# A change to a kernel

A Trainium2 kernel in raw Bass. Each change is traced through the code before it is run; then its result is given, and at the end why.

## The inputs

From the reference program:

~~~python
D_MODEL = 1024
BATCH = 1
SEQ = 256
DEPTH = 2
GRID_W = 64
CTX_LEN = 256
HEAD_DIM = 64
ROPE_BASE = 10000.0
EPS = 1e-6
NEG_INF = -1e30
Q_BLOCK = 128
MLA_HEADS = 8
MLA_NOPE = 64
MLA_ROPE = 32
MLA_V = 64
MLA_Q_RANK = 256
MLA_KV_RANK = 128
MLA_IN = MLA_Q_RANK + MLA_KV_RANK + MLA_ROPE
NA_HEADS = 8
NA_KR_MAX = 8
NA_KC = 16
NA_CB = 16
NA_KB = 2 * NA_KC
SWA_HEADS = 16
SWA_KV_HEADS = 2
SWA_WINDOW = 128
SWA_BLOCK = 128
D_FF = (-(-8 * D_MODEL // 3) + 255) // 256 * 256
EVEN_IN = MLA_IN + 3 * NA_HEADS * HEAD_DIM
EVEN_OUT = MLA_HEADS * MLA_V + NA_HEADS * HEAD_DIM
ODD_IN = (SWA_HEADS + 2 * SWA_KV_HEADS) * HEAD_DIM
ODD_OUT = SWA_HEADS * HEAD_DIM
N_EVEN = (DEPTH + 1) // 2
N_ODD = DEPTH // 2
GROUP_WIDTH = D_MODEL // 4
N_GROUPS = 5
MIX_WIDTH = N_GROUPS * GROUP_WIDTH
POOL_WINDOWS = (2, 4, 8, 16)
POOL_CH = GROUP_WIDTH // len(POOL_WINDOWS)
CONV_WIDTH = 31
SHORT_CONV_WIDTH = 3
DIFF_HEADS = 4
DIFF_HEAD_DIM = GROUP_WIDTH // (2 * DIFF_HEADS)
MEM_HEADS = 4
def setup_inputs(seed=0):
    out = dict(first_inputs(seed))
    for name, value in second_inputs(seed + 1).items():
        if name != "x":
            out[name + "_2"] = value
    return out
def setup_inputs(seed=0):
    import zlib
    import numpy as np
    out = dict(_drawn_inputs(seed))
    spreads = {}
    factors = {'mla_q_norm': 8.0,
     'mla_kv_norm': 8.0,
     'na_rel_bias': 8.0,
     'swa_sinks': 8.0,
     'conv_ln_g_2': 5.105,
     'conv_ln_b_2': 5.705,
     'diff_qk_norm_2': 6.627,
     'diff_subln_2': 6.081,
     'mem_norm_2': 4.293,
     'mem_qk_norm_2': 3.991,
     'group_norm_2': 2.784,
     'norm_ffn_2': 7.885}
    for name, (base, spread) in spreads.items():
        noise = np.random.default_rng([zlib.crc32(name.encode()), seed]).standard_normal(out[name].shape)
        drawn = base * np.exp(spread * noise) if base else spread * noise
        out[name] = jnp.asarray(drawn.astype(out[name].dtype))
    for name, factor in factors.items():
        out[name] = (out[name] * factor).astype(out[name].dtype)
    return out
~~~

## The kernel

This version passes the check below. Parts that the changes do not touch are left out, as marked.

~~~python
from contextlib import ExitStack, contextmanager
import numpy as np
import concourse.bass as bass
from concourse import mybir
F32 = mybir.dt.float32
F32R = mybir.dt.float32r
U32 = mybir.dt.uint32
ACT = mybir.ActivationFunctionType
ALU = mybir.AluOpType
AX = mybir.AxisListType
P = 128
D = 1024
DC = D // P
LAT = 256
CTX = 256
TOK = LAT + CTX
EPS = 1e-6
NEG = -1e30
# ... lines 19 to 25 stand in the diff
MLA_H = 8
NA_H = 8
SWA_PAIRS = 8
GW = 256
PEER_H = 8
NKEY = 128
TOPK = 16
class Queue:
    def __init__(self, eng, sem):
        self.eng, self.sem, self.n, self.base = eng, sem, 0, 0
    def __call__(self, ins):
        ins.then_inc(self.sem, 1)
        self.n += 1
        return (self.sem, self.base + self.n)
    def wait(self, *tokens):
        for t in tokens:
            if t is not None:
                self.eng.wait_ge(t[0], t[1])
    def last(self):
        return (self.sem, self.base + self.n)
    def begin(self, i, per):
        self.start, self.per, self.i = self.n, per, i
        self.base, self.n = i * per + self.start, 0
    def before(self, k):
        assert self.start + k > self.per, (self.start, k, self.per)
        return (self.sem, self.i * self.per + (self.start - self.per + k))
    def end(self, passes):
        assert self.n == self.per, (self.n, self.per)
        self.base, self.n = 0, self.start + passes * self.per
class Ring:
    AHEAD, READY0, FREED0 = 3, 2, 1
    def __init__(self, nc, raw, hi, lo, sems, total):
        self.nc, self.raw, self.hi, self.lo, self.total = nc, raw, hi, lo, total
        self.loaded, self.rounded, self.ready, self.freed = sems
        self.units = self.taken = self.split_n = 0
        self.base_u = self.base_h = 0
        self.looping = False
    def load(self, src):
        k = self.units
        self.units += 1
        s = k % NSLOT
        m = 2 * (k - NSLOT) + 1
        self.nc.sync.wait_ge(self.ready[m % 4], self.base_h + (m // 4 + 1 + self.READY0))
        width = int(np.prod(src.shape[1:]))
        dst = self.raw[:, s, 0:width]
        if len(src.shape) == 3:
            dst = dst.rearrange("p (c n) -> p c n", c=src.shape[1])
        self.nc.sync.dma_start(dst, src).then_inc(self.loaded[s], 16)
    def split(self):
# ... lines 75 to 81 left out
        self.nc.scalar.wait_ge(self.freed[x], self.base_h + (m // 4 + self.FREED0))
        self.nc.scalar.activation(self.hi[:, x, :], raw, ACT.Copy).then_inc(self.rounded[x], 1)
        self.nc.vector.wait_ge(self.rounded[x], self.base_h + (m // 4 + 1))
        self.nc.vector.tensor_tensor(self.lo[:, x, :], raw, self.hi[:, x, :], ALU.subtract)\
            .then_inc(self.ready[x], 1)
    def take(self):
        m = self.taken
        self.nc.tensor.wait_ge(self.ready[m % 4], self.base_h + (m // 4 + 1 + self.READY0))
        return self.hi[:, m % 4, :], self.lo[:, m % 4, :]
    def free(self, ins):
        m = self.taken
        self.taken += 1
        ins.then_inc(self.freed[m % 4], 1)
# ... lines 95 to 100 stand in the diff
        self.base_u, self.base_h = i * (per // NSLOT), i * (per // 2)
    def end(self, passes):
        assert self.units == self.start + self.per and 2 * self.units == self.taken
        self.units = self.start + passes * self.per
        self.taken = 2 * self.units
        self.split_n = self.taken + self.AHEAD
        self.base_u = self.base_h = 0
        self.looping = False
def build(nc, io, stop=None):
    ctx = ExitStack()
    counter = [0]
    def sem(name):
        return ctx.enter_context(nc.semaphore(name))
    def sb(scope, name, shape, dt=F32):
        counter[0] += 1
        return scope.enter_context(nc.sbuf_tensor(f"{name}_{counter[0]}", shape, dt))
    with ctx:
        pe = Queue(nc.tensor, sem("pe_done"))
        dve = Queue(nc.vector, sem("dve_done"))
        act = Queue(nc.scalar, sem("act_done"))
        pool = Queue(nc.gpsimd, sem("pool_done"))
        queues = (pe, dve, act, pool)
        bank = [ctx.enter_context(nc.psum_tensor(f"bank{b}", [P, 512], F32)) for b in range(8)]
        hT = sb(ctx, "hT", [P, DC, TOK])
        raw = sb(ctx, "raw", [P, NSLOT, SLOT])
# ... lines 126 to 129 left out
        ident, group32, group64, swap8, swap16 = (cmat[:, j, :] for j in range(5))
        gvec = sb(ctx, "gvec", [P, 8 + 2 * 113])
        eps = sb(ctx, "eps", [P, 1])
        stats = sb(ctx, "stats", [P, 2, 20])
        block1 = ctx.enter_context(ExitStack())
        modT = sb(block1, "modT", [P, 96, 2])
        ring = Ring(nc, raw, w_hi, w_lo,
                    [[sem(f"{name}{x}") for x in range(4)] for name in ("loaded", "rounded", "ready", "freed")],
                    2 * UNITS)
        def join():
            for q in queues:
                q.wait(*(o.last() for o in queues if o.n))
        @contextmanager
        def loop(passes, units, **per):
            join()
            used = [(q, per.get(n, 0)) for q, n in ((pe, "pe"), (dve, "dve"), (act, "act"), (pool, "pool"))]
# ... lines 146 to 156 stand in the diff
            for dst, src in pairs:
                nc.scalar.dma_start(dst, src).then_inc(s, 16)
            return (s, 16 * len(pairs))
        got_x = fetch("x", (hT[:], io["h0"]), (cmat[:], io["cmat"]), (gvec[:], io["gvec"]))
        dve(nc.vector.memset(ones[:], 1.0))
        dve(nc.vector.memset(eps[:], EPS))
        for q in queues:
            q.wait(got_x)
        join()
        for x in range(4):
            nc.tensor.matmul(bank[7][:, 0:2], ones[:], ones[:, 0:2], start=True, stop=True).then_inc(ring.freed[x], 1)
            for n in range(ring.READY0):
                at = x * ring.READY0 + n
                nc.vector.memset(stats[:, 0, at:at + 1], 0.0).then_inc(ring.ready[x], 1)
        for x in range(4):
            dve.wait((ring.ready[x], ring.READY0))
        for _ in range(ring.AHEAD):
            ring.split()
        with ExitStack() as scope:
# ... lines 176 to 181 left out
            got = fetch("c", (cT[:], io["cT"]), (modb[:], io["mod_b"]), (pair_sum[:], io["pair_sum"]))
            act.wait(got)
            dve.wait(got)
            t = act(nc.scalar.activation(silu_c[:], cT[:], ACT.Silu))
            act.wait(t)
            t = act(nc.scalar.activation(parts[:, :, 0:2], silu_c[:], ACT.Copy))
            dve.wait(t)
            dve(nc.vector.tensor_tensor(parts[:, :, 2:4], silu_c[:], parts[:, :, 0:2], ALU.subtract))
            for _ in range(8):
                pe.wait(dve.last())
                pe(nc.tensor.matmul(bank[7][:, 0:2], ones[:], ones[:, 0:2], start=True, stop=True))
            with loop(12, 8, pe=8, dve=2, act=2) as i:
                for half in range(2):
# ... lines 195 to 197 left out
                    pe.wait(act.before(half + 1))
                    for c in range(DC):
                        hi, lo = ring.take()
                        nc.tensor.matmul(out[0:4, :], parts[:, c, :], hi, start=(c == 0), stop=False)
                        full = ring.free(nc.tensor.matmul(out[0:4, :], parts[:, c, :], lo, start=False,
                                                          stop=(c == DC - 1)))
                    act.wait(full, pe.before(4 * half + 4))
                    filled = act(nc.scalar.activation(row[:, half, :], out[0:4, :], ACT.Copy))
                    pe.wait(filled, dve.before(half + 1))
# ... lines 207 to 212 left out
                    at = bass.ds(i * 8 + 4 * half, 4)
# ... lines 214 to 224 left out
        def flat(ap):
            return ap.rearrange("p a b -> p (a b)")
# ... lines 227 to 230 left out
        def inv_rms(sets, scope, banks=(7,)):
# ... lines 232 to 238 left out
            read, at, n, spans = [], 0, 0, []
# ... lines 240 to 266 left out
            for (span, width, ng, group, _), t in zip(spans, rooted):
# ... lines 268 to 282 left out
                last = pe(m)
            return out, last
        def scale_rows(dst, src, gain, inv, ready):
            dve.wait(ready)
            return dve(nc.vector.scalar_tensor_tensor(out=dst, in0=src, scalar=gain, in1=inv,
                                                      op0=ALU.mult, op1=ALU.mult))
        def norms(items, banks=(7,)):
            with ExitStack() as scope:
                inv, ready = inv_rms([(src, width, group) for _, src, _, width, group, _ in items], scope, banks)
                jobs = [(dst[c], src[c], gain[c], inv[n], pairs and pairs[c])
                        for n, (dst, src, gain, _, _, pairs) in enumerate(items) for c in range(len(src))]
                rounded = {}
                for n in range(len(jobs) + 2):
                    if n < len(jobs):
                        dst, src, gain, r, pair = jobs[n]
                        t = scale_rows(dst, src, gain, r, ready)
                        if pair is not None:
                            act.wait(t)
                            rounded[n] = act(nc.scalar.activation(pair[0], dst, ACT.Copy))
                    if n - 2 in rounded:
                        dst, _, _, _, pair = jobs[n - 2]
                        dve.wait(rounded[n - 2])
                        dve(nc.vector.tensor_tensor(pair[1], dst, pair[0], ALU.subtract))
                join()
        def columns(gains, n):
            return [gains[:, c:c + 1] for c in range(n)]
        def split_to(pair, src, full):
            hi, lo = pair
            act.wait(full)
            t = act(nc.scalar.activation(hi, src, ACT.Copy))
            dve.wait(t)
            return dve(nc.vector.tensor_tensor(lo, src, hi, ALU.subtract))
        def modulate(l, first, lo, width):
            with ExitStack() as scope:
                tmp = sb(scope, "tmp", [P, DC, width])
# ... lines 318 to 324 left out
                for n_, item in enumerate(work + [None, None]):
                    if item is not None:
                        token[n_] = scaled(*item)
                        c, at, n, v = item
# ... lines 329 to 331 left out
                    if n_ >= 2:
                        c, at, n, v = work[n_ - 2]
# ... lines 334 to 339 left out
        def product(out, cuts, x, width):
            c, total = 0, sum(cuts)
            for n in cuts:
                for part in (min(n, 4), n - 4):
                    assert part > 0
                    hi, lo = ring.take()
                    for j in range(part):
                        w = slice(j * P, (j + 1) * P)
                        x_hi, x_lo = x(c)
                        nc.tensor.matmul(out[:, 0:width], hi[:, w], x_hi, start=(c == 0), stop=False)
                        nc.tensor.matmul(out[:, 0:width], hi[:, w], x_lo, start=False, stop=False)
                        mm = nc.tensor.matmul(out[:, 0:width], lo[:, w], x_hi, start=False, stop=(c == total - 1))
                        c += 1
                    full = ring.free(mm)
            return full
        def load_tile(w, tile, cuts):
            c = 0
            for n in cuts:
                if isinstance(tile, int):
                    src = w[tile, :, c:c + n, :]
                else:
                    src = w[bass.ds(tile, 1), :, c:c + n, :].rearrange("a p c n -> (a p) c n")
                ring.load(src)
                c += n
        def short_projection(w, tiles, cuts, x, width, finish):
            freed = [None] * 4
            for n, t in enumerate(tiles):
                load_tile(w, t, cuts)
                pe.wait(freed[n % 4])
                full = product(bank[n % 4], cuts, x, width)
                freed[n % 4] = finish(t, bank[n % 4], full)
        def residual_projection(w, cuts, x, width, lo, gain):
            segs = [(0, CTX, 1), (CTX, LAT, 0)] if lo == 0 else [(CTX, LAT, 0)]
            ns = len(segs)
            with loop(2, 4 * len(cuts), dve=4 * ns) as i:
                for t in range(4):
                    load_tile(w, i * 4 + t, cuts)
                    pe.wait(dve.before(ns * (t + 1)))
                    full = product(bank[t], cuts, x, width)
                    dve.wait(full)
# ... lines 380 to 388 left out
        def small_products(w, tiles, chunks, x, width, finish):
            freed = [None] * 4
            for t in range(tiles):
                pe.wait(freed[t % 4])
# ... lines 393 to 404 left out
        def rope(x, tiles, width, swap, cos, sin, tmp):
            freed = [None, None]
            for n, t in enumerate(tiles):
                pe.wait(freed[n % 2])
# ... lines 409 to 415 left out
        def attention(groups, span, scale, prob, turned, stats, filler=iter(()), fill=0):
# ... lines 417 to 452 left out
            def weigh(g):
                grp, b = groups[g], g % 2
                dve.wait(act.last())
                if grp["sink"] is not None:
                    t = dve(nc.vector.tensor_tensor(den[:, b, :], den[:, b, :], extra[:, b, :], ALU.add))
                    dve.wait(t)
                t = dve(nc.vector.reciprocal(rec[:, b, :], den[:, b, :]))
                dve.wait(t)
                if grp["combine"] is not None:
                    act.wait(t)
                    firsts = [act(nc.scalar.activation(prob[:, b, r, 0:grp["keys"][r]], prob[:, b, r, 0:grp["keys"][r]],
                                                       ACT.Copy, scale=rec[:, b, r:r + 1])) for r in range(2)]
                    t = dve(nc.vector.tensor_scalar(rec[:, b, 2:4], rec[:, b, 2:4], grp["combine"], None,
                                                    ALU.mult))
                    dve.wait(t)
                    for r in range(2):
                        n = grp["keys"][r]
                        dve.wait(firsts[r])
                        w = dve(nc.vector.scalar_tensor_tensor(
                            out=prob[:, b, r, 0:n], in0=prob[:, b, 2 + r, 0:n],
                            scalar=rec[:, b, 2 + r:3 + r], in1=prob[:, b, r, 0:n],
                            op0=ALU.mult, op1=ALU.add))
                    weighed[g] = [w]
                    return
                act.wait(t)
                out = []
                for r in range(4):
                    n = grp["keys"][r]
                    p = prob[:, b, r, 0:n]
                    if r % 2:
                        out.append(act(nc.scalar.activation(p, p, ACT.Copy, scale=rec[:, b, r:r + 1])))
                    else:
                        out.append(dve(nc.vector.tensor_scalar(p, p, rec[:, b, r:r + 1], None, ALU.mult)))
                weighed[g] = out
            def turn(g, st):
                grp, b = groups[g], g % 2
                rows = 2 if grp["combine"] is not None else 4
# ... lines 490 to 539 left out
        def plain_copy(q, dst, src):
            if q is dve:
                return dve(nc.vector.tensor_copy(dst, src))
            return act(nc.scalar.activation(dst, src, ACT.Copy))
        def evacuate_to(place):
            def finish(t, psum, full):
                dst = place(t)
                q = dve if t % 2 else act
                q.wait(full)
                return plain_copy(q, dst, psum[:, 0:dst.shape[-1]])
            return finish
        def ffn(l, lo, width):
            modulate(l, 3, lo, width)
            with ExitStack() as scope:
# ... lines 554 to 557 left out
                with loop(FC // 2, 4, act=4, dve=4) as i:
                    for t in range(2):
                        ready = []
                        for kind in range(2):
                            load_tile(io[f"w_gate_up{l}"], i * 4 + (2 * t + kind), [DC])
                            pe.wait(dve.before(2 * t + 1))
                            ready.append(product(bank[2 * t + kind], [DC], lambda c: split_a(c, lo, width), width))
                        act.wait(ready[0], dve.before(2 * t + 1))
                        s = act(nc.scalar.activation(gate[:, t, :], bank[2 * t][:, 0:width], ACT.Silu))
                        dve.wait(ready[1], s, dve.before(2 * t + 2))
# ... lines 568 to 573 left out
        def dump(name, ap):
            s = sem("dump")
# ... lines 576 to 578 left out
            act.eng.dma_start(io[name], ap).then_inc(s, 16)
            act.eng.wait_ge(s, 16)
        modulate(0, 0, 0, TOK)
        with ExitStack() as scope:
# ... lines 583 to 587 left out
            with ExitStack() as mla:
# ... lines 589 to 599 left out
                with ExitStack() as up:
# ... lines 601 to 604 left out
                    tmp = sb(up, "tmp", [P, 2, LAT])
# ... lines 606 to 610 left out
                    pe.wait(dve.last(), act.last())
                    for g in range(4):
                        ring.load(io["even_v"][g])
                    for c in range(DC):
                        hi, lo = ring.take()
                        for st in range(4):
                            rows = slice(st * P, (st + 1) * P)
# ... lines 618 to 620 left out
                        full = ring.free(mm)
                    for st in range(4):
                        q = dve if st % 2 else act
                        q.wait(full)
                        plain_copy(q, nav[:, st, :], bank[st][:])
                    for q in queues:
                        q.wait(got, got_up)
# ... lines 628 to 635 left out
                    act.wait(pe.last())
                    plain_copy(act, ckv_row[:].rearrange("p a b -> p (a b)"), bank[6][:])
                    join()
                    freed = [None] * 4
                    for h in range(MLA_H):
                        lo = (h % 2) * HD
                        pe.wait(freed[h % 4])
# ... lines 643 to 686 left out
            with ExitStack() as nas:
# ... lines 688 to 690 left out
                got = fetch("na", (bias[:], io["na_bias"]))
                dve.wait(got)
# ... lines 693 to 721 left out
        with ExitStack() as scope:
# ... lines 723 to 728 left out
            tmp = sb(scope, "tmp", [P, 2, LAT])
# ... lines 730 to 734 left out
            got = fetch("swa", (mask[:], io["swa_mask"]), (trig[:], io["trig64"]),
# ... lines 736 to 740 left out
            for e in queues:
                e.wait(got)
# ... lines 743 to 769 left out
        xT = [hT[:, c, CTX:] for c in range(DC)]
# ... lines 771 to 774 left out
        G_COLS = 113
# ... lines 776 to 779 left out
        def split_x(c):
            return x_hi[:, c, :], x_lo[:, c, :]
# ... lines 782 to 794 left out
        def mixer(l):
            g0 = 8 + l * G_COLS
            def gain(off, n=1):
                return gvec[:, g0 + off:g0 + off + n]
            with ExitStack() as scope:
# ... lines 800 to 822 left out
                got = fetch(f"mixer{l}", (memT[:], io["memT"]), (pool_w[:], io["pool_w"][l]), (conv_pw[:], io["conv_pw"][l]),
                            (inv_count[:], io["inv_count"]), (dist[:], io["dist"]),
                            (flat(lamp[:]), io["lam"][l:l + 1, :].to_broadcast([P, P])))
                for e in queues:
                    e.wait(got)
                with ExitStack() as inner:
                    tmp = sb(inner, "tmp", [P, DC, LAT])
# ... lines 830 to 835 left out
                with loop(4, 4, act=4) as i:
                    for t in range(4):
                        load_tile(w_in, i * 4 + t, [DC])
                        pe.wait(act.before(t + 1))
                        full = product(bank[t], [DC], split_x, LAT)
                        act.wait(full)
# ... lines 842 to 867 left out
                def diff_group(h):
                    lo, half, scale = 32 * h, (h % 2) * HD, 32 ** -0.5
# ... lines 870 to 908 left out
                def branches():
# ... lines 910 to 923 left out
                    yield dve.wait(dve(nc.vector.tensor_tensor(pooled[:], pooled[:], inv_count[:], ALU.mult)))
                    yield pe.wait(dve(nc.vector.tensor_tensor(pooled[:], pooled[:], proj[:, 0:2, :], ALU.subtract)))
# ... lines 926 to 935 left out
                    yield dve.wait(dve(nc.vector.tensor_scalar(gate, gate, 1.0, None, ALU.add)))
                    yield dve.wait(dve(nc.vector.reciprocal(gate, gate)))
# ... lines 938 to 941 left out
                    yield dve.wait(dve(nc.vector.tensor_tensor(pad[:, 1, :, 1:1 + LAT], proj[:, 14:16, :],
                                                               proj[:, 10:12, :], ALU.mult)))
                    yield from depthwise(y[:, 6:8, :], pad[:, 1], g0 + G_SCONV, 3)
                    dve.wait(dve.last())
                    yield dve(nc.vector.tensor_tensor(y[:, 6:8, :], y[:, 6:8, :], proj[:, 12:14, :], ALU.mult))
# ... lines 947 to 951 left out
                join()
# ... lines 953 to 955 left out
                a = act(nc.scalar.activation(work[:, 1, 0, 0:LAT], bank[7][:, 0:LAT], ACT.Copy, scale=1.0 / GW))
                dve.wait(a)
                for c in range(2):
                    dve(nc.vector.tensor_tensor(conv[:, c, :], conv[:, c, :], work[:, 1, 0, 0:LAT], ALU.subtract))
                cs = [conv[:, c, :] for c in range(2)]
                norms([head_norm(y[:, 4:6, :], HD, gain(G_SUB)),
                       (cs, cs, columns(gain(G_LNG, 2), 2), LAT, P, None)], (4, 5))
                dve(nc.vector.tensor_scalar(y[:, 4:6, :], y[:, 4:6, :], 1.0 - lam_init, None, ALU.mult))
                for c in range(2):
                    a = act(nc.scalar.activation(conv[:, c, :], conv[:, c, :], ACT.Silu, bias=gain(G_LNB + c)))
                pe.wait(a)
                small_products(conv_pw, 2, 2, lambda c: conv[:, c, :], LAT, evacuate_to(lambda t: y[:, 2 + t, :]))
                items = []
                for g in range(5):
                    ys = [y[:, 2 * g + c, :] for c in range(2)]
                    items.append((ys, ys, columns(gain(G_GROUP + 2 * g, 2), 2), LAT, P,
                                  [(y_hi[:, 2 * g + c, :], y_lo[:, 2 * g + c, :]) for c in range(2)]))
                norms(items, (0, 1, 2))
# ... lines 974 to 1031 stand in the diff
                         lambda values, index, src, scratch: v.match_replace(scratch, values[:, 0:8], src, -3.0e38),
                         lambda values, index, src, scratch: v.max(values[:, 8:16], scratch),
                         lambda values, index, src, scratch: v.max_index(index[:, 8:16], values[:, 8:16], scratch))
                for step in steps:
# ... lines 1036 to 1106 stand in the diff
            ut, vt = io[f"u{l}"], io[f"v{l}"]
            zero = sb(scope, "zero", [P, P])
            pe.wait(dve(nc.vector.memset(zero[:], 0.0)))
            acc = [bank[2], bank[3], bank[4], bank[5]]
            for b in acc:
                nc.tensor.matmul(b[:], zero[:], hT[:, 0, :], start=True, stop=False, skip_group_check=True)
            def scores(s):
                return product(bank[s], [DC], split_x, LAT)
            def weigh(s, i2, full, read):
# ... lines 1116 to 1122 stand in the diff
            def add_up(s, ready):
                pe.wait(ready)
                for half in range(2):
                    hi, lo = ring.take()
                    for tt in range(2):
                        rows, out = slice(tt * P, (tt + 1) * P), acc[2 * tt + half][:]
                        for w, v in ((wt_hi, hi), (wt_hi, lo), (wt_lo, hi)):
                            m = nc.tensor.matmul(out, w[:, s, rows], v, start=False, stop=False,
                                                 skip_group_check=True)
                    full = ring.free(m)
                return full
# ... lines 1134 to 1152 stand in the diff
            load(vt, NKEY - 1)
            r0 = dve.last()
            f1 = scores(1)
            r1 = weigh(1, NKEY - 1, f1, None)
            add_up(0, r0)
            last = add_up(1, r1)
            act.wait(last)
            dve.wait(last)
            rowbuf = gates[:, 0:8, :].rearrange("p a b -> p (a b)")
            for n in range(4):
                q = act if n % 2 else dve
                plain_copy(q, rowbuf[:, n * 512:(n + 1) * 512], acc[n][:])
            join()
            freed = [None, None]
            for n in range(8):
                pe.wait(freed[n % 2])
                for tt in range(2):
                    m = nc.tensor.transpose(bank[n % 2][:, tt * P:(tt + 1) * P],
                                            rowbuf[:, tt * D + n * P:tt * D + (n + 1) * P], ident)
                dve.wait(pe(m))
                freed[n % 2] = dve(nc.vector.tensor_tensor(xT[n], xT[n], bank[n % 2][:, 0:LAT], ALU.add))
            join()
        for l in range(2):
# ... lines 1176 to 1178 left out
            peer(l)
            if stop == f"peer{l}":
                return dump("dump", hT[:])
        stored = sem("stored")
        nc.sync.wait_ge(dve.sem, dve.n)
        nc.sync.dma_start(io["out"], hT[:, :, CTX:]).then_inc(stored, 16)
# ... lines 1185 to 1190 left out
def _constants():
# ... lines 1192 to 1199 left out
    rows, cols = t // GRID_W, t % GRID_W
# ... lines 1201 to 1217 left out
    return dict(pair_sum=np.stack([np.arange(4) % 2 == v for v in range(2)], 1).astype(f), cmat=np.stack([eye, groups(32), groups(64), swap(8), swap(16)], 1), trig32=trig(32),
                trig64=trig(64), dist=dist, swa_mask=mask, inv_count=inv_count,
                iota=np.broadcast_to(np.arange(P, dtype=f), (P, P)))
# ... lines 1221 to 1291 left out
def kernel(**inputs):
# ... lines 1293 to 1296 left out
    io = {k: nc.dram_tensor(f"in_{k}", v.shape, F32, kind="ExternalInput").ap() for k, v in arrays.items()}
    io["out"] = nc.dram_tensor("out", (P, DC, LAT), F32, kind="ExternalOutput").ap()
# ... lines 1299 to 1302 left out
~~~

## The check

Each version is built for the chip and then run in the instruction-level simulator with its race detector on. The run must end, and the outputs must be finite and agree with the reference within bounds. A version can fail by a data race, a semaphore race, a deadlock, NaN or inf, wrong values, a read of memory that it has not written, or a refusal by the build. The simulator fills memory that was never written with NaN and refuses most reads of bytes that still belong to an earlier tile.

## Change 1, to the kernel above

~~~diff
--- before.py
+++ after.py
@@ -19,7 +19,8 @@
 DFF = 2816
 FC = DFF // P
 NSLOT = 4
-UNITS = 96 + (12 + 4 + 8) + (10 + 8) + 2 * (44 + 24) + 2 * (18 + 2 + 4 + 16 + 16 + 256)
+EARLY = 33
+UNITS = 96 + (12 + 4 + 8) + (10 + 8) + 2 * (44 + 24) + 2 * (18 + 2 + 4 + 16 + 16 + 256 - EARLY)
 SLOT = 1024
 GRID_W = 64
 HD = 64
@@ -95,6 +96,9 @@
         token = (self.freed[m % 4], self.base_h + (m // 4 + 1 + self.FREED0))
         self.split()
         return token
+    def latest(self):
+        m = self.taken - 1
+        return (self.freed[m % 4], self.base_h + (m // 4 + 1 + self.FREED0))
     def begin(self, i, per):
         assert per % NSLOT == 0 and self.split_n == self.taken + self.AHEAD and self.units * 2 == self.taken
         self.start, self.per, self.looping = self.units, per, True
@@ -146,11 +150,13 @@
             with nc.Fori(0, passes) as i:
                 for q, n in used:
                     q.begin(i, n)
-                ring.begin(i, units)
+                if units:
+                    ring.begin(i, units)
                 yield i
             for q, _ in used:
                 q.end(passes)
-            ring.end(passes)
+            if units:
+                ring.end(passes)
             join()
         def fetch(group, *pairs):
             s = sem(f"fetched_{group}")
@@ -974,58 +980,84 @@
                 residual_projection(io[f"w_out{l}"], [5, 5], lambda c: (y_hi[:, c, :], y_lo[:, c, :]), LAT, CTX, None)
         def peer(l):
             g0 = 8 + l * G_COLS
-            with ExitStack() as scope:
-                tmp = sb(scope, "tmp", [P, DC, LAT])
-                norms([([tmp[:, c, :] for c in range(DC)], xT, columns(gvec[:, g0 + G_FFN:g0 + G_FFN + 8], DC),
-                        LAT, P, [split_x(c) for c in range(DC)])])
             with ExitStack() as whole:
                 slots = sb(whole, "slots", [P, 3, LAT])
                 iota = sb(whole, "iota", [P, P])
+                early = sb(whole, "early", [P, EARLY, LAT])
                 with ExitStack() as scope:
-                    qT = sb(scope, "qT", [P, 16, LAT])
-                    subkeys = sb(scope, "subkeys", [P, 16, NKEY])
-                    iota16 = sb(scope, "iota16", [P, TOPK])
-                    got = fetch(f"peer{l}", (subkeys[:], io["subkeys"][l]), (iota[:], io["iota"]))
-                    with loop(4, 4, act=4) as i:
-                        for t in range(4):
-                            load_tile(io[f"w_peer{l}"], i * 4 + t, [DC])
-                            pe.wait(act.before(t + 1))
-                            full = product(bank[t], [DC], split_x, LAT)
-                            act.wait(full)
-                            act(nc.scalar.activation(flat(qT[:, bass.ds(i * 4 + t, 1), :]), bank[t][:, 0:LAT],
-                                                     ACT.Copy))
-                    for e in queues:
-                        e.wait(got)
-                    dve(nc.vector.tensor_copy(iota16[:], iota[:, 0:TOPK]))
-                    for tt in range(2):
-                        with ExitStack() as tile:
-                            route(tile, tt, qT, subkeys, iota16, slots)
-                            join()
-                experts(l, slots, iota, whole)
-        def route(tile, tt, qT, subkeys, iota16, slots):
-            sc = sb(tile, "sc", [P, 16, NKEY])
-            rest = sb(tile, "rest", [P, 16, NKEY])
-            top = sb(tile, "top", [P, 16, TOPK])
-            top_i = sb(tile, "top_i", [P, 16, TOPK], U32)
-            top_f = sb(tile, "top_f", [P, 16, TOPK])
-            cand = sb(tile, "cand", [P, PEER_H, TOPK, TOPK])
-            pick = sb(tile, "pick", [P, PEER_H, TOPK, TOPK])
-            best = sb(tile, "best", [P, PEER_H, TOPK])
-            best_i = sb(tile, "best_i", [P, PEER_H, TOPK], U32)
-            part_i = sb(tile, "part_i", [P, PEER_H, TOPK], U32)
-            part_f = sb(tile, "part_f", [P, PEER_H, TOPK])
-            res = sb(tile, "res", [P, 3, PEER_H, TOPK])
-            small = sb(tile, "small", [P, 2, PEER_H])
+                    xn = sb(scope, "xn", [P, DC, LAT])
+                    sc = sb(scope, "sc", [P, 2, 16, NKEY])
+                    norms([([xn[:, c, :] for c in range(DC)], xT, columns(gvec[:, g0 + G_FFN:g0 + G_FFN + 8], DC),
+                            LAT, P, [split_x(c) for c in range(DC)])])
+                    with ExitStack() as queries:
+                        qT = sb(queries, "qT", [P, 16, LAT])
+                        subkeys = sb(queries, "subkeys", [P, 16, NKEY])
+                        got = fetch(f"peer{l}", (subkeys[:], io["subkeys"][l]), (iota[:], io["iota"]))
+                        with loop(4, 4, act=4) as i:
+                            for t in range(4):
+                                load_tile(io[f"w_peer{l}"], i * 4 + t, [DC])
+                                pe.wait(act.before(t + 1))
+                                full = product(bank[t], [DC], split_x, LAT)
+                                act.wait(full)
+                                act(nc.scalar.activation(flat(qT[:, bass.ds(i * 4 + t, 1), :]), bank[t][:, 0:LAT],
+                                                         ACT.Copy))
+                        for e in queues:
+                            e.wait(got)
+                        for tt in range(2):
+                            for g in range(4):
+                                for j in range(4):
+                                    n = 4 * g + j
+                                    m = nc.tensor.matmul(bank[4 * tt + g][:, j * P:(j + 1) * P],
+                                                         qT[:, n, tt * P:(tt + 1) * P], subkeys[:, n, :],
+                                                         start=True, stop=True)
+                                m = pe(m)
+                                act.wait(m)
+                                plain_copy(act, flat(sc[:, tt, 4 * g:4 * g + 4, :]), bank[4 * tt + g][:])
+                        for n in range(2):
+                            ring.load(io[f"v{l}"][n])
+                        join()
+                    score_early(l, scope, xn, early)
+                    route(scope, sc, iota, slots)
+                    join()
+                experts(l, slots, iota, early, whole)
+        u_loaded = [sem(f"u_loaded{s}") for s in range(3)]
+        def score_early(l, scope, xn, early):
+            u_raw = sb(scope, "u_raw", [P, 3, SLOT])
+            passes = EARLY // 3
+            with nc.Fori(0, passes, engines=(nc.tensor.engine, nc.scalar.engine, nc.sync.engine)) as i:
+                pe.begin(i, 3)
+                act.begin(i, 3)
+                for s in range(3):
+                    nc.sync.wait_ge(*pe.before(s + 1))
+                    nc.sync.dma_start(u_raw[:, s, :], io[f"u{l}"][bass.ds(i * 3 + s, 1)].rearrange(
+                        "a p n -> (a p) n")).then_inc(u_loaded[s], 16)
+                    pe.wait((u_loaded[s], i * 16 + 16 * (l * passes + 1)), act.before(s + 1))
+                    for c in range(DC):
+                        m = nc.tensor.matmul(bank[s][:, 0:LAT], u_raw[:, s, c * P:(c + 1) * P], xn[:, c, :],
+                                             start=(c == 0), stop=(c == DC - 1))
+                    act.wait(pe(m))
+                    act(nc.scalar.activation(flat(early[:, bass.ds(i * 3 + s, 1), :]), bank[s][:, 0:LAT], ACT.Gelu))
+            pe.end(passes)
+            act.end(passes)
+        def route(scope, sc, iota, slots):
+            rest = sb(scope, "rest", [P, 16, NKEY])
+            top = sb(scope, "top", [P, 16, TOPK])
+            top_i = sb(scope, "top_i", [P, 16, TOPK], U32)
+            top_f = sb(scope, "top_f", [P, 16, TOPK])
+            cand = sb(scope, "cand", [P, PEER_H, TOPK, TOPK])
+            pick = sb(scope, "pick", [P, PEER_H, TOPK, TOPK])
+            best = sb(scope, "best", [P, PEER_H, TOPK])
+            best_i = sb(scope, "best_i", [P, PEER_H, TOPK], U32)
+            part_i = sb(scope, "part_i", [P, PEER_H, TOPK], U32)
+            part_f = sb(scope, "part_f", [P, PEER_H, TOPK])
+            res = sb(scope, "res", [P, 2, 3, PEER_H, TOPK])
+            small = sb(scope, "small", [P, 2, 2, PEER_H])
+            full = [P, PEER_H, TOPK, TOPK]
+            places = iota[:, 0:TOPK].unsqueeze(1).unsqueeze(1).to_broadcast(full)
+            halves = top[:].rearrange("p (h j) k -> p h j k", j=2)
+            keys = top_f[:].rearrange("p (h j) k -> p h j k", j=2)
+            wide = rest[:].rearrange("p (h j) k -> p h (j k)", j=2)
             v = nc.vector
-            for g in range(4):
-                for j in range(4):
-                    n = 4 * g + j
-                    m = nc.tensor.matmul(bank[g][:, j * P:(j + 1) * P], qT[:, n, tt * P:(tt + 1) * P],
-                                         subkeys[:, n, :], start=True, stop=True)
-                m = pe(m)
-                act.wait(m)
-                a = plain_copy(act, flat(sc[:, 4 * g:4 * g + 4, :]), bank[g][:])
-            dve.wait(a)
             def top16(lists):
                 steps = (lambda values, index, src, scratch: v.max(values[:, 0:8], src),
                          lambda values, index, src, scratch: v.max_index(index[:, 0:8], values[:, 0:8], src),
@@ -1036,71 +1068,71 @@
                     for item in lists:
                         t = dve(step(*item))
                     dve.wait(t)
-            top16([(top[:, n, :], top_i[:, n, :], sc[:, n, :], rest[:, n, :]) for n in range(16)])
-            t = dve(v.tensor_copy(top_f[:], top_i[:]))
-            dve.wait(t)
-            full = [P, PEER_H, TOPK, TOPK]
-            halves = top[:].rearrange("p (h j) k -> p h j k", j=2)
-            keys = top_f[:].rearrange("p (h j) k -> p h j k", j=2)
-            t = dve(v.tensor_tensor(cand[:], halves[:, :, 0, :].unsqueeze(3).to_broadcast(full),
-                                    halves[:, :, 1, :].unsqueeze(2).to_broadcast(full), ALU.add))
-            dve.wait(t)
-            wide = rest[:].rearrange("p (h j) k -> p h (j k)", j=2)
-            top16([(best[:, h, :], best_i[:, h, :], flat(cand[:, h, :, :]), wide[:, h, :]) for h in range(PEER_H)])
-            t = dve(v.tensor_tensor(res[:, 0], best[:], best[:, :, 0:1].to_broadcast([P, PEER_H, TOPK]), ALU.subtract))
-            act.wait(t)
-            t = act(nc.scalar.activation(res[:, 0], res[:, 0], ACT.Exp))
-            dve.wait(t)
-            t = dve(v.tensor_reduce(small[:, 0, :], res[:, 0], AX.X, ALU.add))
-            dve.wait(t)
-            t = dve(v.reciprocal(small[:, 1, :], small[:, 0, :]))
-            dve.wait(t)
-            dve(v.tensor_tensor(res[:, 0], res[:, 0], small[:, 1, :].unsqueeze(2).to_broadcast([P, PEER_H, TOPK]),
-                                ALU.mult))
-            for j, (op, arg) in enumerate(((ALU.logical_shift_right, 4), (ALU.bitwise_and, 15))):
-                t = dve(v.tensor_scalar(part_i[:], best_i[:], arg, None, op))
-                dve.wait(t)
-                t = dve(v.tensor_copy(part_f[:], part_i[:]))
-                dve.wait(t)
-                t = dve(v.tensor_tensor(pick[:], part_f[:].unsqueeze(3).to_broadcast(full),
-                                        iota16[:].unsqueeze(1).unsqueeze(1).to_broadcast(full), ALU.is_equal))
-                dve.wait(t)
-                t = dve(v.tensor_tensor(pick[:], pick[:], keys[:, :, j, :].unsqueeze(2).to_broadcast(full), ALU.mult))
-                dve.wait(t)
-                t = dve(v.tensor_reduce(res[:, 1 + j], pick[:], AX.X, ALU.add))
-                dve.wait(t)
-            pe.wait(dve.last())
-            for j in range(3):
-                m = nc.tensor.transpose(bank[5][:, j * P:(j + 1) * P], flat(res[:, j]), ident)
-            m = pe(m)
-            dve.wait(m)
-            dve(v.tensor_copy(slots[:, :, tt * P:(tt + 1) * P], bank[5][:, 0:3 * P].rearrange("p (j t) -> p j t", j=3)))
-        def experts(l, slots, iota, scope):
-            gates = sb(scope, "gates", [P, NKEY, LAT])
+            for tt in range(2):
+                dve.wait(dve.last())
+                top16([(top[:, n, :], top_i[:, n, :], sc[:, tt, n, :], rest[:, n, :]) for n in range(16)])
+                dve.wait(dve(v.tensor_copy(top_f[:], top_i[:])))
+                dve.wait(dve(v.tensor_tensor(cand[:], halves[:, :, 0, :].unsqueeze(3).to_broadcast(full),
+                                             halves[:, :, 1, :].unsqueeze(2).to_broadcast(full), ALU.add)))
+                top16([(best[:, h, :], best_i[:, h, :], flat(cand[:, h, :, :]), wide[:, h, :])
+                       for h in range(PEER_H)])
+                dve(v.tensor_tensor(res[:, tt, 0], best[:], best[:, :, 0:1].to_broadcast([P, PEER_H, TOPK]),
+                                    ALU.subtract))
+                for j, (op, arg) in enumerate(((ALU.logical_shift_right, 4), (ALU.bitwise_and, 15))):
+                    dve.wait(dve(v.tensor_scalar(part_i[:], best_i[:], arg, None, op)))
+                    dve.wait(dve(v.tensor_copy(part_f[:], part_i[:])))
+                    dve.wait(dve(v.tensor_tensor(pick[:], part_f[:].unsqueeze(3).to_broadcast(full), places,
+                                                 ALU.is_equal)))
+                    dve.wait(dve(v.tensor_tensor(pick[:], pick[:], keys[:, :, j, :].unsqueeze(2).to_broadcast(full),
+                                                 ALU.mult)))
+                    dve.wait(dve(v.tensor_reduce(res[:, tt, 1 + j], pick[:], AX.X, ALU.add)))
+            act.wait(dve.last())
+            dve.wait(act(nc.scalar.activation(res[:, :, 0], res[:, :, 0], ACT.Exp)))
+            dve.wait(dve(v.tensor_reduce(small[:, 0], res[:, :, 0], AX.X, ALU.add)))
+            dve.wait(dve(v.reciprocal(small[:, 1], small[:, 0])))
+            for tt in range(2):
+                t = dve(v.tensor_tensor(res[:, tt, 0], res[:, tt, 0],
+                                        small[:, 1, tt].unsqueeze(2).to_broadcast([P, PEER_H, TOPK]), ALU.mult))
+            pe.wait(t)
+            for tt in range(2):
+                for j in range(3):
+                    m = nc.tensor.transpose(bank[6 + tt][:, j * P:(j + 1) * P], flat(res[:, tt, j]), ident)
+                dve.wait(pe(m))
+                dve(v.tensor_copy(slots[:, :, tt * P:(tt + 1) * P],
+                                  bank[6 + tt][:, 0:3 * P].rearrange("p (j t) -> p j t", j=3)))
+        def experts(l, slots, iota, early, scope):
+            gates = sb(scope, "gates", [P, NKEY - EARLY, LAT])
             with ExitStack() as onehot:
-                here = sb(onehot, "here", [P, 3, 8])
-                first = sb(onehot, "first", [P, 8, P])
-                second = sb(onehot, "second", [P, 8, P])
-                with loop(LAT // 8, 0, dve=3, pe=2, act=2) as i:
-                    dve.wait(dve.before(3))
-                    seen = dve(nc.vector.tensor_copy(here[:], slots[:, :, bass.ds(i * 8, 8)]))
-                    dve.wait(seen)
-                    for s in range(8):
-                        if s % 4 == 0:
-                            dve.wait(pe.before(s // 4 + 1))
-                        nc.vector.tensor_scalar(first[:, s, :], iota[:], here[:, 1, s:s + 1], None, ALU.is_equal)
-                        made = nc.vector.tensor_scalar(second[:, s, :], iota[:], here[:, 2, s:s + 1],
-                                                       here[:, 0, s:s + 1], ALU.is_equal, ALU.mult)
-                        if s % 4 == 3:
-                            pe.wait(dve(made), act.before(s // 4 + 1))
-                            b = bank[s // 4]
-                            for k in range(s - 3, s + 1):
-                                m = nc.tensor.matmul(b[:, (k % 4) * P:(k % 4 + 1) * P], first[:, k, :],
-                                                     second[:, k, :], start=True, stop=True)
-                            act.wait(pe(m))
-                            act(nc.scalar.activation(
-                                gates[:, :, bass.ds(i * 8 + (s - 3), 4)].rearrange("p k t -> p t k"),
-                                b[:].rearrange("p (t k) -> p t k", t=4), ACT.Copy))
+                here = sb(onehot, "here", [P, 2, 4])
+                first = sb(onehot, "first", [P, 2, 4, P])
+                second = sb(onehot, "second", [P, 2, 4, P])
+                row_no = iota[:].unsqueeze(1).to_broadcast([P, 4, P])
+                with loop(LAT // 8, 0, dve=8, pe=2, act=4) as i:
+                    for s in range(2):
+                        tokens = bass.ds(i * 8 + 4 * s, 4)
+                        dve.wait(pe.before(s + 1))
+                        dve(nc.vector.tensor_copy(here[:, s, :], slots[:, 0, tokens]))
+                        made = [dve(nc.vector.tensor_tensor(
+                            rows[:, s], row_no, slots[:, k, tokens].unsqueeze(2).to_broadcast([P, 4, P]),
+                            ALU.is_equal)) for rows, k in ((second, 2), (first, 1))]
+                        act.wait(made[0])
+                        for k in range(4):
+                            m = nc.scalar.activation(second[:, s, k, :], second[:, s, k, :], ACT.Copy,
+                                                     scale=here[:, s, k:k + 1])
+                        pe.wait(made[1], act(m))
+                        pe.wait(act.before(2 * s + 2), dve.before(4 * s + 4))
+                        b = bank[s]
+                        for k in range(4):
+                            m = nc.tensor.matmul(b[:, k * P:(k + 1) * P], first[:, s, k, :], second[:, s, k, :],
+                                                 start=True, stop=True)
+                        m = pe(m)
+                        g = b[:].rearrange("p (t k) -> p t k", t=4)
+                        act.wait(m)
+                        act(nc.scalar.activation(gates[:, :, tokens].rearrange("p k t -> p t k"), g[:, :, EARLY:],
+                                                 ACT.Copy))
+                        dve.wait(m)
+                        e = early[:, :, tokens].rearrange("p k t -> p t k")
+                        dve(nc.vector.tensor_tensor(e, g[:, :, 0:EARLY], e, ALU.mult))
             ge = sb(scope, "ge", [P, 2, LAT])
             wt_hi = sb(scope, "wt_hi", [P, 2, LAT], F32R)
             wt_lo = sb(scope, "wt_lo", [P, 2, LAT], F32R)
@@ -1116,7 +1148,8 @@
                 act.wait(full)
                 g = act(nc.scalar.activation(ge[:, s, :], bank[s][:, 0:LAT], ACT.Gelu))
                 dve.wait(g)
-                at = gates[:, i2, :] if isinstance(i2, int) else flat(gates[:, bass.ds(i2, 1), :])
+                n = i2 - EARLY
+                at = gates[:, n, :] if isinstance(n, int) else flat(gates[:, bass.ds(n, 1), :])
                 g = dve(nc.vector.tensor_tensor(ge[:, s, :], ge[:, s, :], at, ALU.mult))
                 act.wait(read)
                 return split_to((wt_hi[:, s, :], wt_lo[:, s, :]), ge[:, s, :], g)
@@ -1134,19 +1167,35 @@
             def load(src, i2):
                 ring.load(src[i2] if isinstance(i2, int) else
                           src[bass.ds(i2, 1)].rearrange("a p n -> (a p) n"))
-            load(ut, 0)
-            weigh(0, 0, scores(0), None)
-            with loop(NKEY // 2 - 1, 4, act=4, dve=4) as i:
-                load(ut, i * 2 + 1)
-                load(vt, i * 2)
-                load(ut, i * 2 + 2)
-                load(vt, i * 2 + 1)
+            def split_early(s, i2):
+                at = early[:, i2, :] if isinstance(i2, int) else flat(early[:, bass.ds(i2, 1), :])
+                return split_to((wt_hi[:, s, :], wt_lo[:, s, :]), at, ring.latest())
+            def early_tiles(first, n, ready):
+                for t in range(n):
+                    after = split_early((t + 1) % 2, first + (t + 1))
+                    add_up(t % 2, ready)
+                    ready = after
+                return ready
+            early_tiles(0, 2, split_early(0, 0))
+            with loop((EARLY - 5) // 4, 4, act=4, dve=4) as i:
+                for t in range(4):
+                    load(vt, i * 4 + (t + 2))
+                early_tiles(i * 4 + 2, 4, dve.before(4))
+            load(vt, EARLY - 3)
+            load(vt, EARLY - 2)
+            early_tiles(EARLY - 3, 2, dve.last())
+            with loop((NKEY - EARLY) // 2, 4, act=4, dve=4) as i:
+                n = i * 2 + (EARLY - 1)
+                load(ut, n + 1)
+                load(vt, n)
+                load(ut, n + 2)
+                load(vt, n + 1)
                 pe.wait(act.before(1))
                 f1 = scores(1)
-                r1 = weigh(1, i * 2 + 1, f1, None)
+                r1 = weigh(1, n + 1, f1, None)
                 v0 = add_up(0, dve.before(4))
                 f2 = scores(0)
-                r0 = weigh(0, i * 2 + 2, f2, v0)
+                r0 = weigh(0, n + 2, f2, v0)
                 add_up(1, r1)
             load(ut, NKEY - 1)
             load(vt, NKEY - 2)
~~~

### Trace

1. Hunks in the diff's order.
   - Constants: `EARLY = 33`; `UNITS` drops 33 per layer.
   - `Ring.latest()`: a token on `freed` for the last half taken.
   - `loop`: `ring.begin` and `ring.end` are skipped when `units` is 0.
   - `peer`: `early`, `xn` and a two-half `sc` are added. Key scores use banks 0-7, and two ring loads of `v` move forward.
   - `score_early`: `u_raw` (3 slots), `u_loaded[0..2]`, banks 0-2, a `Fori` on three engines.
   - `route`: both token halves in one body, transposes into banks 6 and 7.
   - `experts` one-hot loop: `here`, `first`, `second` with two sets, banks 0 and 1; `gates` has 95 tiles and `early` is scaled in place.
   - `weigh`: index `i2 - EARLY`.
   - Tail: `split_early`, `early_tiles`, two loops.

2. Do the ring counts agree? `v`: tiles 0, 1 ahead; 28//4 = 7 passes of 4 give 2..29; then 30, 31; 47 passes give 32..125; then 126, 127. That is 128. `u`: the 47 passes give 33..126, then 127, so 95. The sum 223 equals 256 - 33. At the early loop, two units were loaded and four halves taken since `w_peer`, so the `begin` assert holds. The one-hot loop has two units loaded but not taken, and `if units` skips the assert there.

3. Can sync stall the ring? After `w_peer` the ACT stream already holds splits of the next three halves, waiting for `loaded`. `ring.load(io[f"v{l}"][n])` for n = 0, 1 stands before the sync waits of `score_early`, so those splits proceed. In `early_tiles(0, 2, ...)`, the second free issues a split of `v2`, before `split_early(0, 2)`. Its load is in the next loop on sync, which `join` does not hold; it needs only unit k-2 split. No cycle appears.

4. Does `u_raw` overwrite live bytes? It is allocated after `queries` closes, and sync is not in `queues`, so `join()` does not order it. Sync waits on `pe.before(s + 1)`: start-2, start-1, start on the first trip. The last four PE tokens are groups g = 0..3 of tt = 1. If `u_raw` takes the place of `qT` (1 KiB per n), slot 0 covers n 0..3, finished at start-3; slot 1 covers 4..7, finished at start-2; slot 2 covers 8..11, finished at start-1. Each wait is one token beyond its need. Placement by the allocator is not printed; with stack placement this closes.

5. Steady state of `score_early`, i = 5: sync waits start+12+s+1, the matmul token of pass 4 slot s, before refilling. PE waits `u_loaded[s]` at 16*6 in layer 0; in layer 1, trip 0, 16*12 after 11 earlier loads. Last trip i = 10 reaches 16*11. PE also waits `act.before(s + 1)` before rewriting bank s. `early` gets tiles 0..32, all 33.

6. `route`: DVE reads `sc` after the `join`. Each `dve.wait(dve(...))` closes the chains over `part_i`, `part_f`, `pick`; `dve.wait(dve.last())` protects `top` and `rest` in the second half. `Exp` covers `res[:, :, 0]` after `act.wait(dve.last())`; `small[:, 0]` is [P, 2, 8], matching the reduce. `pe.wait(t)` precedes the transposes. `score_early` uses banks 0-2, these use 6 and 7; DVE drains bank 6 while PE fills bank 7. `iota` arrives before `e.wait(got)`. No fault here.

7. One-hot counts per pass: DVE per s is `here`, two compares, one multiply, thus 8; PE 2; ACT scale and copy twice, thus 4. All match `dve=8, pe=2, act=4`. `dve.wait(pe.before(s + 1))` guards `first` and `second`; the matmul had waited for the ACT scaling, which also ends the reads of `here`. `made[0]` follows the `here` copy on the FIFO DVE queue.

8. Who reads bank s after the matmul? `act.wait(m)` then ACT copies `g[:, :, EARLY:]`; `dve.wait(m)` then DVE computes `nc.vector.tensor_tensor(e, g[:, :, 0:EARLY], e, ALU.mult)`. Both use `b = bank[s]`, all 128 partitions. Is one ordered after the other? Trip 0, s = 0: ACT is released by PE token start+1, DVE by the same token. ACT's preceding work is the scaling of `second`, done before the matmul; DVE's is the two compares, also done. ACT waits for no DVE token and DVE for no ACT token between `m` and these reads. The PE wait on `act.before(2 * s + 2), dve.before(4 * s + 4)` orders only the next trip's writer after both.

9. Does reading disjoint columns excuse it? Viewed as t by k, each 512-byte token row gives DVE columns 0..32 and ACT 33..127, inside one 2 KiB bank. The Trainium skill (PSUM) states that two engines on one bank and quadrant at once raise `PSUM_COLLISION`, ScalarE read with VectorE read included, disjoint columns or not; the guard must be by bank. So the two reads start from one signal and contend on the same bank, on trips 0, 16 and 31 alike, for both s. The old loop had one reader, ACT. Elsewhere in printed code each bank has one evacuating engine, as in `q = dve if t % 2 else act`.

10. Tail: `latest()` at the start of an early pass gives m = taken-1 with `base_h` = 2i, matching eight halves over four semaphores. `split_early` writes the slot read by the tile just issued and waits for that. `dve.before(4)` is the split of the even tile made at the end of the previous pass. Second loop: n = 2i+32, `weigh` index 2i; last i = 46 gives gates 92 and 93, then 94 for tile 127. `wt[1]` is rewritten only after `f1`, which follows the earlier `add_up` on PE. These close.

11. Space: `early` 33 KiB plus `gates` 95 KiB equals the old 128 KiB; one-hot buffers stay near 8 KiB. The routing phase adds about 60 KiB to `early`, below that peak.

12. Weighing: ring counts, waits and indices agree, so deadlock and wrong indexing look unlikely. The unordered ACT and DVE reads of banks 0 and 1 are released together on every trip, hence met on any schedule. The remaining uncertainty is whether the checker counts two reads of a bank as a conflict. The forecast is a PSUM bank conflict in the one-hot loop.

Verdict before the run: it fails with a data race (chance of passing: 30 in 100).

### Result

The version failed with a data race.

~~~text
PsumBankConflict: PSUM bank conflict (core 0): DVE READ(bank0) and the earlier Activation READ(bank0) both use PSUM bank 0, partitions 0-31, and nothing orders them: the earlier instruction is Activation instruction #1357 and engine DVE is only synchronized with Activation instructions through #1356.
Prior Instruction I-10977 : ACT Activation out=[dt.float32@gates_147_set:R[Activation_tmp_10975][[24320, 128], [1, 4], [256, 95]]] in=[dt.float32@bank0_set+33:[[512, 128], [128, 4], [1, 95]], 0, 1, 0] func=ActivationFunctionType.Copy  update:S[act_done]++1
Current Instruction I-10981 : DVE TensorTensor out=[dt.float32@early_126_set:R[DVE_tmp_10982][[8448, 128], [1, 4], [256, 33]]] in=[dt.float32@bank0_set:[[512, 128], [128, 4], [1, 33]], dt.float32@early_126_set:R[DVE_tmp_10982][[8448, 128], [1, 4], [256, 33]]] op=AluOpType.mult  update:S[dve_done]++1
~~~

## Trying a fix

Steps 8 and 9 already found this: DVE's READ(bank0) of columns 0..32 and Activation #1357's READ of bank0+33 follow the same matmul token, and DVE is synchronized with Activation only through #1356. A repair must make DVE wait for the ACT copy, for both values of `s`.

~~~diff
--- before.py
+++ after.py
@@ -1131,5 +1131,5 @@
                         act(nc.scalar.activation(gates[:, :, tokens].rearrange("p k t -> p t k"), g[:, :, EARLY:],
                                                  ACT.Copy))
-                        dve.wait(m)
+                        dve.wait(m, act.last())
                         e = early[:, :, tokens].rearrange("p k t -> p t k")
                         dve(nc.vector.tensor_tensor(e, g[:, :, 0:EARLY], e, ALU.mult))
~~~

`act.last()` is then the token of the copy into `gates`, so DVE reads bank `s` only after ACT has left it; the next matmul there already waits for both. The copy needs only `m`, so no cycle forms, and the counts 8, 2 and 4 stay. No space is added. The remaining risk is a fault in the tail or in layer 1 that this one hid. Chance of passing: 87 in 100.

The patched version passed the check.

The run confirms that making DVE wait for the ACT copy clears the conflict and that the forecast's feared hidden faults do not show; the patched version was not run on a chip. The patch cures the fault with just the order needed. It gives up the overlap of the copy into `gates` and the multiply into `early` for one bank. The try says that a repair must make DVE wait for the ACT copy; that is too strict, since the opposite order, with the ACT copy waiting for the DVE multiply, would order the two reads as well. The printed code shows no other place to mend.

## Why change 1 failed

The deciding rule is on the Trainium skill's PSUM page: any two engines on one bank and quadrant need ordering, reads against reads and disjoint columns included. Before the change ACT alone evacuated these banks, and PE waited for that copy before its next matmul there. A chip would be harmed when the reads overlap: the page reports error 1004 and mostly wrong data (not run here).

The trace in hindsight. The forecast was right. Steps 8 and 9 decided it, and they hold. The result settles step 12's doubt whether two reads count.

Step 3 is false in "needs only unit k-2 split": `m = 2 * (k - NSLOT) + 1` with `NSLOT = 4` waits for unit k-4. The conclusion of no cycle stands, and the patched version ran to its end.

Step 11 is false in "adds about 60 KiB": `xn` 8, `sc` 16, `u_raw` 12 and the buffers of `route` 32.1 make 68.1 KiB. With `early` that is about 101 KiB, still below the later 136 KiB.

Step 4 leaned on unseen allocator placement, as it said.

To carry over. When a change splits the evacuation of one PSUM bank between ACT and DVE and both touch the same 32-partition quadrant, check that waits order one read after the other, directly or through another engine; disjoint columns do not excuse them.
